# A change to a kernel

A Trainium2 kernel in Tile for eight cores. Each change is traced through the code before it is run; then its result is given, and at the end why.

## The inputs

From the reference program:

~~~python
D_MODEL = 1024
BATCH = 1
SEQ = 512
DEPTH = 2
N_EVEN = (DEPTH + 1) // 2
N_ODD = DEPTH // 2
D_A = D_MODEL // 2
D_B = D_MODEL // 2
CONV_A = 31
CONV_B = 3
D_IN_EVEN = 2 * D_A + 3 * D_B
D_RNN = D_MODEL
RNN_BLOCK = 256
RNN_HEADS = D_RNN // RNN_BLOCK
CONV_C = 4
LRU_C = 8.0
N_EXPERTS = 16
N_EXPERT_GROUPS = 4
EXPERTS_PER_GROUP = N_EXPERTS // N_EXPERT_GROUPS
TOP_K = 2
D_EXPERT = D_MODEL
MOE_BLOCK = 128
LN_EPS = 1e-5
ALPHA = (2.0 * DEPTH) ** 0.25
BETA = (8.0 * DEPTH) ** -0.25
kernel_name = "hybrid_conformer_shortconv_rglru_grouped_moe_deepnorm"
_drawn_inputs = setup_float32
def setup_float32(seed: int = 0) -> dict:
    key = jax.random.key(0)
    ks = jax.random.split(key, 26)
    nrm = lambda k, shape, s: jax.random.normal(k, shape, jnp.float32) * s
    a0 = jax.random.uniform(ks[19], (N_ODD, D_RNN), jnp.float32, 0.9, 0.999)
    s0 = a0 ** (1.0 / LRU_C)
    lam = jnp.log(s0) - jnp.log1p(-s0)
    return {
        "x": nrm(ks[0], (BATCH, SEQ, D_MODEL), 1.0),
        "ln1_g": 1.0 + nrm(ks[1], (DEPTH, D_MODEL), 0.02),
        "ln1_b": nrm(ks[2], (DEPTH, D_MODEL), 0.02),
        "ln2_g": 1.0 + nrm(ks[3], (DEPTH, D_MODEL), 0.02),
        "ln2_b": nrm(ks[4], (DEPTH, D_MODEL), 0.02),
        "even_w_in": nrm(ks[5], (N_EVEN, D_MODEL, D_IN_EVEN), D_MODEL ** -0.5),
        "even_a_dw": nrm(ks[6], (N_EVEN, CONV_A, D_A), CONV_A ** -0.5),
        "even_a_dw_b": nrm(ks[7], (N_EVEN, D_A), 0.02),
        "even_a_ln_g": 1.0 + nrm(ks[8], (N_EVEN, D_A), 0.02),
        "even_a_ln_b": nrm(ks[9], (N_EVEN, D_A), 0.02),
        "even_b_dw": nrm(ks[10], (N_EVEN, CONV_B, D_B), CONV_B ** -0.5),
        "even_w_out": nrm(ks[11], (N_EVEN, D_A + D_B, D_MODEL), BETA * (D_A + D_B) ** -0.5),
        "odd_w_in": nrm(ks[12], (N_ODD, D_MODEL, 2 * D_RNN), D_MODEL ** -0.5),
        "odd_c_dw": nrm(ks[13], (N_ODD, CONV_C, D_RNN), CONV_C ** -0.5),
        "odd_c_dw_b": nrm(ks[14], (N_ODD, D_RNN), 0.02),
        "odd_w_gate_a": nrm(ks[15], (N_ODD, RNN_HEADS, RNN_BLOCK, RNN_BLOCK), RNN_BLOCK ** -0.5),
        "odd_b_gate_a": nrm(ks[16], (N_ODD, RNN_HEADS, RNN_BLOCK), 0.02),
        "odd_w_gate_x": nrm(ks[17], (N_ODD, RNN_HEADS, RNN_BLOCK, RNN_BLOCK), RNN_BLOCK ** -0.5),
        "odd_b_gate_x": nrm(ks[18], (N_ODD, RNN_HEADS, RNN_BLOCK), 0.02),
        "odd_lam": lam,
        "odd_w_out": nrm(ks[20], (N_ODD, D_RNN, D_MODEL), BETA * D_RNN ** -0.5),
        "w_router": nrm(ks[21], (D_MODEL, N_EXPERTS), D_MODEL ** -0.5),
        "b_router": nrm(ks[22], (N_EXPERTS,), 0.01),
        "moe_w1": nrm(ks[23], (DEPTH, N_EXPERTS, D_MODEL, D_EXPERT), D_MODEL ** -0.5),
        "moe_w3": nrm(ks[24], (DEPTH, N_EXPERTS, D_MODEL, D_EXPERT), D_MODEL ** -0.5),
        "moe_w2": nrm(ks[25], (DEPTH, N_EXPERTS, D_EXPERT, D_MODEL), BETA * D_EXPERT ** -0.5),
    }
def setup_float32(seed=0):
    import zlib
    import numpy as np
    out = dict(_drawn_inputs(seed))
    spreads = {}
    factors = {'even_a_ln_g': 3.03, 'even_a_ln_b': 4.335, 'odd_b_gate_a': 32.962, 'odd_b_gate_x': 8.0}
    for name, (base, spread) in spreads.items():
        noise = np.random.default_rng([zlib.crc32(name.encode()), seed]).standard_normal(out[name].shape)
        drawn = base * np.exp(spread * noise) if base else spread * noise
        out[name] = __import__('jax').numpy.asarray(drawn.astype(out[name].dtype))
    for name, factor in factors.items():
        out[name] = (out[name] * factor).astype(out[name].dtype)
    return out
def setup_inputs():
    return {k: jnp.asarray(v).astype(jnp.bfloat16) for k, v in setup_float32(0).items()}
~~~

## The kernel

This version passes the check below.

~~~python
import numpy as np
import ml_dtypes
import concourse.bass as bass
from concourse import mybir
BF = mybir.dt.bfloat16
F32 = mybir.dt.float32
AF = mybir.ActivationFunctionType
ALU = mybir.AluOpType
AX = mybir.AxisListType
GROUP = [list(range(8))]
ALPHA = float((2.0 * 2) ** 0.25)
EPS = 1e-5
P = 128
CAP = 128
IN_W = 289
W0 = 67
OWN = 64
def input_shard_spec():
    c = ("core_a", "core_b", "hbm")
    g = ("core_a", "core_b")
    return {
        "even_a_dw": (None, None, g),
        "even_a_dw_b": (None, g),
        "even_b_dw": (None, None, g),
        "moe_w1": (None, c, None, None),
        "moe_w3": (None, c, None, None),
        "moe_w2": (None, c, None, None),
    }
def _tables():
    eye = np.eye(P, dtype=np.float32)
    tri = (np.arange(P)[:, None] < np.arange(P)[None, :]).astype(np.float32)
    iota = np.broadcast_to(np.arange(P, dtype=np.float32)[None, :], (P, P))
    one = np.ones((P, P), np.float32)
    consts = np.concatenate([eye, 0.5 * eye, one, one / 1024.0, one / 512.0, tri, iota], axis=1)
    core = np.zeros((8, P, 16), np.float32)
    for c in range(8):
        core[c, :, 9] = c % 2
        if c > 0:
            core[c, :, c - 1] = 1.0
            core[c, :, 8] = 1.0
    bf = ml_dtypes.bfloat16
    return consts.astype(bf), core.reshape(8 * P, 16)
def kernel(tc, ins, outs):
    from contextlib import ExitStack
    nc = tc.nc
    with ExitStack() as ctx:
        ctx.enter_context(tc.manual_schedule())
        _body(ctx, tc, nc, ins, outs[0])
def _body(ctx, tc, nc, ins, out):
    pool = ctx.enter_context(tc.sbuf_pool(name="one", bufs=1))
    wpool = ctx.enter_context(tc.sbuf_pool(name="w", bufs=11))
    fpool = ctx.enter_context(tc.sbuf_pool(name="f", bufs=12))
    bpool = ctx.enter_context(tc.sbuf_pool(name="b", bufs=7))
    spool = ctx.enter_context(tc.sbuf_pool(name="s", bufs=2))
    pspool = ctx.enter_context(tc.psum_pool(name="ps", bufs=8))
    def ps(shape=(P, 512), dt=F32):
        return pspool.tile(list(shape), dt, tag="ps", name="ps")
    def ft(shape=(P, 8, W0), dt=F32):
        return fpool.tile(list(shape), dt, tag="f", name="ft")
    def bt(shape=(P, 8, W0)):
        return bpool.tile(list(shape), BF, tag="b", name="bt")
    def small(shape, dt=F32, tag=None):
        return spool.tile(list(shape), dt, tag=tag or "s%d" % int(np.prod(shape[1:])), name="sm")
    def bc(ap, shape, axis=1):
        return ap.unsqueeze(axis).to_broadcast(list(shape))
    consts_np, core_np = _tables()
    consts_d = nc.inline_tensor(consts_np, name="consts_tab")
    core_d = nc.inline_tensor(core_np, name="core_tab")
    x = ins["x"]
    xw_all = wpool.tile([P, 4, 1024], BF, tag="w", name="xw")
    xw, xw2 = xw_all[:, 0:3], xw_all[:, 3]
    winA = wpool.tile([P, 4, 8, P], BF, tag="w", name="winA")
    diagA = wpool.tile([P, 31, P], BF, tag="w", name="diagA")
    xT_all = wpool.tile([P, 8, IN_W + P], BF, tag="w", name="xT")
    xT, winB = xT_all[:, :, 0:IN_W], xT_all[:, :, IN_W:IN_W + P]
    coret = pool.tile([P, 16], F32, name="coret")
    consts = pool.tile([P, 7 * P], BF, name="consts")
    prm = pool.tile([P, P], BF, name="prm")
    adw = pool.tile([P, P], BF, name="adw")
    nc.sync.dma_start(out=adw[0:31, :], in_=ins["even_a_dw"][0])
    nc.scalar.dma_start(out=consts[:], in_=consts_d[:, :])
    ident, half, ones, ones1k, ones512, tri, iota = (consts[:, i * P:(i + 1) * P] for i in range(7))
    nc.sync.dma_start(out=adw[31:34, :], in_=ins["even_b_dw"][0])
    nc.sync.dma_start(out=adw[34:35, :], in_=ins["even_a_dw_b"][:, :])
    sp_pid = nc.sync.partition_id()
    sp_g, sp_h = sp_pid // 2, sp_pid % 2
    act_pid = nc.scalar.partition_id()
    dve_pid = nc.vector.partition_id()
    dve_h, own_h = dve_pid % 2, dve_pid // 4
    nc.sync.dma_start(out=xw[:, 1, :], in_=x[0, bass.ds(sp_h * 256, P), :])
    nc.sync.dma_start(out=xw[:, 2, :], in_=x[0, bass.ds(sp_h * 256 + P, P), :])
    nc.sync.dma_start(out=xw[64:128, 0, :], in_=x[0, bass.ds(((sp_h + 1) % 2) * 256 + 192, 64), :])
    nc.scalar.dma_start(out=coret[:], in_=core_d[bass.ds(act_pid * P, P), :])
    win0 = ins["even_w_in"][0].rearrange("(k p) n -> p k n", p=P)
    wsec = {}
    for i, (nm, c0) in enumerate((("ag", 512), ("av", 0), ("bc", 1536), ("bx", 2048), ("bb", 1024))):
        wsec[nm] = winA[:, i] if i < 4 else winB
        nc.sync.dma_start(out=wsec[nm], in_=win0[:, :, bass.ds(sp_g * P + c0, P)])
    nc.scalar.dma_start(out=xw2[64:128, :], in_=x[0, bass.ds(act_pid * 64, 64), :])
    nc.scalar.dma_start(out=xw2[0:64, :], in_=x[0, bass.ds(((act_pid + 7) % 8) * 64, 64), :])
    row = 0
    prow = {}
    for nm in ("even_a_ln_g", "even_a_ln_b", "ln1_g", "ln1_b", "ln2_g", "ln2_b", "odd_lam"):
        n = int(np.prod(ins[nm].shape)) // P
        prow[nm] = row
        nc.gpsimd.dma_start(out=prm[row:row + n, :], in_=ins[nm][:, :].rearrange("l (k p) -> (l k) p", p=P))
        row += n
    prow["odd_c_dw"] = row
    nc.gpsimd.dma_start(out=prm[row:row + 32, :], in_=ins["odd_c_dw"][0].rearrange("t (k p) -> (t k) p", p=P))
    row += 32
    wr = pool.tile([P, 8, 16], BF, name="wr")
    nc.gpsimd.dma_start(out=wr[:], in_=ins["w_router"][:, :].rearrange("(k p) n -> p k n", p=P))
    brow = pool.tile([1, 3 * 1024 + 16], BF, name="brow")
    nc.gpsimd.dma_start(out=brow[0:1, 3072:3088], in_=ins["b_router"][:].rearrange("(o n) -> o n", o=1))
    nc.gpsimd.dma_start(out=brow[0:1, 0:1024], in_=ins["odd_c_dw_b"][:, :])
    nc.gpsimd.dma_start(out=brow[0:1, 1024:2048], in_=ins["odd_b_gate_a"][:, :, :].rearrange("o h j -> o (h j)"))
    nc.gpsimd.dma_start(out=brow[0:1, 2048:3072], in_=ins["odd_b_gate_x"][:, :, :].rearrange("o h j -> o (h j)"))
    epst = pool.tile([P, 2], F32, name="epst")
    nc.vector.memset(epst[:, 0:1], EPS)
    nc.vector.memset(epst[:, 1:2], 1e-30)
    dmy = pool.tile([P, 2], F32, name="dmy")
    nc.vector.memset(dmy[:], 1.0)
    def table(fn):
        nc.scalar.activation(dmy[:, 0:1], dmy[:, 1:2], fn)
    table(AF.Tanh)
    NSLOT = 11
    pending = []
    state = {"free": NSLOT, "tiles": {}}
    def plan(key, src, c0):
        pending.append((key, src, c0))
    def pump(n, after=None):
        for _ in range(min(n, len(pending))):
            key, src, c0 = pending.pop(0)
            state["free"] -= 1
            assert state["free"] >= 0
            if src is None:
                t = wpool.tile([P, 16, 256], BF, tag="w", name="wg")
                if after is not None:
                    nc.vector.tensor_copy(t[0:1, 0, 0:1], after)
                    nc.vector.tensor_copy(t[0:1, 8, 0:1], after)
                nc.sync.dma_start(out=t[:, 0:8, :], in_=ins["odd_w_gate_a"][0].rearrange("h (k p) j -> p (h k) j", p=P))
                nc.sync.dma_start(out=t[:, 8:16, :], in_=ins["odd_w_gate_x"][0].rearrange("h (k p) j -> p (h k) j", p=P))
            else:
                t = wpool.tile([P, 8, 512], BF, tag="w", name="wt")
                if after is not None:
                    nc.vector.tensor_copy(t[0:1, 0, 0:1], after)
                nc.sync.dma_start(out=t[:], in_=src.rearrange("(k p) n -> p k n", p=P)[:, :, c0:c0 + 512])
            state["tiles"][key] = t
    def wget(key):
        return state["tiles"][key]
    def wfree(n):
        state["free"] += n
    def plan_moe(l):
        for e in range(2):
            w1, w3, w2 = (ins[n][l, e] for n in ("moe_w1", "moe_w3", "moe_w2"))
            for h in range(2):
                plan((l, e, "w1", h), w1, h * 512)
                plan((l, e, "w3", h), w3, h * 512)
            for h in range(2):
                plan((l, e, "w2", h), w2, h * 512)
    state["free"] -= 4
    for h in range(2):
        plan(("wo0", h), ins["even_w_out"][0], h * 512)
    plan_moe(0)
    win1 = ins["odd_w_in"][0]
    for h in range(2):
        plan(("wx", h), win1, 1024 + h * 512)
    plan("wg", None, 0)
    for h in range(2):
        plan(("wy", h), win1, h * 512)
    for h in range(2):
        plan(("wo1", h), ins["odd_w_out"][0], h * 512)
    plan_moe(1)
    pump(4)
    prmT = pool.tile([P, P], F32, name="prmT")
    adwT = pool.tile([P, 35], F32, name="adwT")
    pt = ps((P, 35))
    nc.tensor.matmul(pt[:], lhsT=adw[0:35, :], rhs=ident[0:35, 0:35], start=True, stop=True)
    nc.vector.tensor_copy(adwT[:], pt[:])
    diagB = pool.tile([P, 3, P], BF, name="diagB")
    for k in range(3):
        nc.vector.tensor_scalar(diagB[:, k, :], ident, scalar1=adwT[:, 31 + k:32 + k], scalar2=None, op0=ALU.mult)
    identm = pool.tile([P, P], BF, name="identm")
    for k in range(31):
        col = adwT[:, k:k + 1]
        if k % 3 == 2:
            nc.scalar.activation(diagA[:, k, :], half, AF.Copy, scale=col)
        else:
            nc.vector.tensor_scalar(diagA[:, k, :], half, scalar1=col, scalar2=None, op0=ALU.mult)
    nc.vector.tensor_scalar(identm[:], ident, scalar1=coret[:, 9:10], scalar2=None, op0=ALU.mult)
    def pcol(nm, i):
        return prmT[:, prow[nm] + i:prow[nm] + i + 1]
    def load_prmT():
        pt2 = ps((P, row))
        nc.tensor.matmul(pt2[:], lhsT=prm[0:row, :], rhs=ident[0:row, 0:row], start=True, stop=True)
        nc.vector.tensor_copy(prmT[:, 0:row], pt2[:])
    diagC = pool.tile([P, 32, P], BF, name="diagC")
    def build_diagC():
        for i in range(32):
            nc.gpsimd.tensor_scalar(diagC[:, i, :], ident, scalar1=pcol("odd_c_dw", i), scalar2=None, op0=ALU.mult)
    spl = pool.tile([P, 8], F32, name="spl")
    def softplus():
        lamc = prmT[:, prow["odd_lam"]:prow["odd_lam"] + 8]
        s0, s1 = small((P, 8), tag="sp0"), small((P, 8), tag="sp1")
        nc.vector.tensor_scalar(s0[:], lamc, scalar1=-1.0, scalar2=None, op0=ALU.mult)
        nc.vector.tensor_tensor(s1[:], s0[:], lamc, op=ALU.max)
        nc.vector.tensor_scalar(s0[:], s0[:], scalar1=0.0, scalar2=None, op0=ALU.max)
        nc.scalar.activation(s1[:], s1[:], AF.Exp, scale=-1.0)
        nc.scalar.activation(s1[:], s1[:], AF.Ln, bias=1.0)
        nc.vector.tensor_tensor(spl[:], s0[:], s1[:], op=ALU.add)
        nc.vector.tensor_scalar(spl[:], spl[:], scalar1=-4.0, scalar2=None, op0=ALU.mult)
    def stats_tail(pm, n):
        mean = small((P, n), tag="st0")
        msq = small((P, n), tag="st1")
        nc.scalar.activation(msq[:], pm[:, 0, :], AF.Square)
        nc.vector.tensor_copy(mean[:], pm[:, 0, :])
        var = small((P, n), tag="st2")
        nc.vector.scalar_tensor_tensor(var[:], in0=pm[:, 1, :], scalar=EPS, in1=msq[:], op0=ALU.add, op1=ALU.subtract)
        std = small((P, n), tag="st3")
        nc.scalar.activation(std[:], var[:], AF.Sqrt)
        return mean, std
    def normalize(z, y, pm, nk, n):
        mean, std = stats_tail(pm, n)
        nc.vector.tensor_tensor(z[:], y[:], bc(mean[:], (P, nk, n)), op=ALU.subtract)
        rstd = small((P, n), tag="st4")
        nc.vector.reciprocal(rstd[:], std[:])
        return rstd
    def layer_norm(xb, halves, off, n, poff, g, b, l, then):
        y, ysq, ybf = ft((P, 8, n)), bt((P, 8, n)), bt((P, 8, n))
        pm = ps((P, 2, n))
        sls = [slice(h * 4, h * 4 + 4) for h in range(2)]
        for h, sl in enumerate(sls):
            nc.vector.scalar_tensor_tensor(y[:, sl, :], in0=xb[:, sl, off:off + n], scalar=ALPHA,
                                           in1=halves[h][:, :, poff:poff + n], op0=ALU.mult, op1=ALU.add)
            nc.scalar.activation(ysq[:, sl, :], y[:, sl, :], AF.Square)
            nc.vector.tensor_copy(ybf[:, sl, :], y[:, sl, :])
        for r, src in enumerate((ybf, ysq)):
            for k in range(8):
                nc.tensor.matmul(pm[:, r, :], lhsT=ones1k, rhs=src[:, k, :], start=(k == 0), stop=(k == 7))
        z, o = ft((P, 8, n)), ft((P, 8, n))
        rstd = normalize(z, y, pm, 8, n)
        then()
        for h, sl in enumerate(sls):
            nc.vector.tensor_tensor(z[:, sl, :], z[:, sl, :], bc(rstd[:], (P, 4, n)), op=ALU.mult)
            for k in range(h * 4, h * 4 + 4):
                gg, bb = pcol(g, l * 8 + k), pcol(b, l * 8 + k)
                if k in (0, 1, 4):
                    nc.scalar.activation(o[:, k, :], z[:, k, :], AF.Identity, scale=gg, bias=bb)
                else:
                    nc.vector.tensor_scalar(o[:, k, :], z[:, k, :], scalar1=gg, scalar2=bb, op0=ALU.mult, op1=ALU.add)
        return o
    every = pool.tile([P, 4, 1024], BF, name="every")
    everyg = pool.tile([P, 4, 16], BF, name="everyg")
    AGPAT = "R (p a) f -> S (R p) a f"
    AGSZ = {"p": 16, "a": 4}
    wrf = pool.tile([P, 8, 16], F32, name="wrf")
    def to_tokens(src_bf, off):
        pt = ps((64, 1024), BF)
        for k in range(8):
            nc.tensor.transpose(pt[:, k * P:(k + 1) * P], src_bf[:, k, off:off + 64], ident)
        return pt
    def route_logits(xf, off):
        pl = ps((64, 16))
        for k in range(8):
            nc.tensor.matmul(pl[:], lhsT=xf[:, k, off:off + 64], rhs=wrf[:, k, :], start=(k == 0), stop=False)
        nc.tensor.matmul(pl[:], lhsT=ones[0:1, 0:64], rhs=brow[0:1, 3072:3088], start=False, stop=True)
        return pl
    def route(pl):
        nmx = small((64, 1), tag="r1")
        nc.vector.tensor_reduce(nmx[:], pl[:], axis=AX.X, op=ALU.max, negate=True)
        e = small((64, 4, 4), tag="r16a")
        nc.scalar.activation(e[:].rearrange("p a b -> p (a b)"), pl[:], AF.Exp, bias=nmx[:])
        m1 = small((64, 4), tag="r4a")
        nc.vector.tensor_reduce(m1[:], e[:], axis=AX.X, op=ALU.max)
        eq = small((64, 4, 4), tag="r16b")
        m1b = bc(m1[:], (64, 4, 4), 2)
        nc.vector.tensor_tensor(eq[:], e[:], m1b, op=ALU.is_equal)
        e2 = small((64, 4, 4), tag="r16c")
        nc.vector.scalar_tensor_tensor(e2[:], in0=eq[:], scalar=-4.0, in1=e[:], op0=ALU.mult, op1=ALU.add)
        m2 = small((64, 4), tag="r4b")
        nc.vector.tensor_reduce(m2[:], e2[:], axis=AX.X, op=ALU.max)
        gs = small((64, 4), tag="r4c")
        nc.vector.tensor_tensor(gs[:], m1[:], m2[:], op=ALU.add)
        gm = small((64, 1), tag="r1b")
        nc.vector.tensor_reduce(gm[:], gs[:], axis=AX.X, op=ALU.max)
        rg = small((64, 1), tag="r1c")
        nc.vector.reciprocal(rg[:], gm[:])
        gsel = small((64, 4), tag="r4d")
        nc.vector.tensor_scalar(gsel[:], gs[:], scalar1=gm[:], scalar2=rg[:], op0=ALU.is_equal, op1=ALU.mult)
        ge = small((64, 4, 4), tag="r16d")
        nc.vector.tensor_tensor(ge[:], e[:], bc(m2[:], (64, 4, 4), 2), op=ALU.is_ge)
        nc.vector.tensor_tensor(ge[:], ge[:], e[:], op=ALU.mult)
        gmine = small((64, 16), BF, tag="gm")
        nc.vector.tensor_tensor(gmine[:].rearrange("p (a b) -> p a b", a=4), ge[:], bc(gsel[:], (64, 4, 4), 2), op=ALU.mult)
        return gmine
    def gather_tokens(xf, off):
        pl = route_logits(xf, off)
        hi = bt((P, 8, 64))
        for h in range(2):
            nc.vector.tensor_copy(hi[:, h * 4:h * 4 + 4, :], xf[:, h * 4:h * 4 + 4, off:off + 64])
        pt = to_tokens(hi, 0)
        gmine = route(pl)
        mine = small((64, 1024), BF, tag="mine")
        nc.scalar.copy(mine[:, 0:512], pt[:, 0:512])
        nc.scalar.copy(mine[:, 512:1024], pt[:, 512:1024])
        table(AF.Silu)
        with tc.collective(replica_groups=GROUP, shared_outs=[every[:], everyg[:]], sems=2) as cc:
            s0, s1 = cc.sems
            i0 = cc.remote_dma_broadcast_einops(every[:], mine[:], remote_sem=s0, repeat=AGPAT, sizes=AGSZ)
            i1 = cc.remote_dma_broadcast_einops(everyg[:], gmine[:], remote_sem=s1, repeat=AGPAT, sizes=AGSZ)
            cc.wait_inc(s0, i0, acquire=[every[:]])
            cc.wait_inc(s1, i1, acquire=[everyg[:]])
    a2a_src = pool.tile([P, 2, 8, 4, W0], BF, name="a2a_src")
    a2a_dst = pool.tile([P, 2, 8, 4 * W0], BF, name="a2a_dst")
    nc.gpsimd.memset(a2a_src[:, :, 0], 0.0)
    def moe(l, npump):
        g2 = small((P, 4, 2), tag="g2")
        nc.vector.tensor_copy(g2[:], everyg[:, :, bass.ds(dve_pid * 2, 2)])
        m2 = small((P, 4, 2), BF, tag="m2")
        mf = small((P, 4, 2), tag="mf")
        nc.vector.tensor_scalar(mf[:], g2[:], scalar1=0.0, scalar2=None, op0=ALU.is_gt)
        nc.vector.tensor_copy(m2[:], mf[:])
        pp = ps((P, 4, 2))
        nc.tensor.matmul(pp[:], lhsT=tri, rhs=m2[:], start=True, stop=False)
        for s in (1, 2, 3):
            nc.tensor.matmul(pp[:, s:4, :], lhsT=ones, rhs=m2[:, 0:4 - s, :], start=False, stop=(s == 3))
        pos = small((P, 4, 2), tag="pos")
        nc.vector.tensor_copy(pos[:], pp[:])
        gbf = small((P, 4, 2), BF, tag="gbf")
        pms = []
        for e in range(2):
            pm = small((P, 4, CAP), BF, tag="pm")
            for a in range(4):
                nc.vector.tensor_scalar(pm[:, a, :], iota[:, 0:CAP], scalar1=pos[:, a, e:e + 1], scalar2=mf[:, a, e:e + 1],
                                        op0=ALU.is_equal, op1=ALU.mult)
            pms.append(pm)
        nc.vector.tensor_copy(gbf[:], g2[:])
        xgs, pts, ys, gsls = [], [], [], []
        for e in range(2):
            pm = pms[e]
            xg = bt((P, 8, CAP))
            for h in range(2):
                pg = ps((P, 4, CAP))
                for k in range(4):
                    for a in range(4):
                        nc.tensor.matmul(pg[:, k, :], lhsT=every[:, a, (h * 4 + k) * P:(h * 4 + k + 1) * P], rhs=pm[:, a, :],
                                         start=(a == 0), stop=(a == 3))
                if h == 0:
                    nc.vector.tensor_copy(xg[:, 0:4, :], pg[:])
                else:
                    nc.scalar.copy(xg[:, 4:8, :], pg[:])
            xgs.append(xg)
        for e in range(2):
            pm = pms[e]
            ptp = ps((P, 4, P), BF)
            for a in range(4):
                nc.tensor.transpose(ptp[:, a, :], pm[:, a, :], ident)
            pt = small((P, P, 4), BF, tag="pt")
            nc.vector.tensor_copy(pt[:].rearrange("s q a -> s a q"), ptp[:])
            pts.append(pt)
            pgt = ps((P, 1))
            for a in range(4):
                nc.tensor.matmul(pgt[:], lhsT=pm[:, a, :], rhs=gbf[:, a, e:e + 1], start=(a == 0), stop=(a == 3))
            gsl = small((P, 1), tag="gsl")
            nc.vector.tensor_copy(gsl[:], pgt[:])
            gsls.append(gsl)
        for e in range(2):
            xg, gsl = xgs[e], gsls[e]
            hT = bt((P, 8, CAP))
            for h in range(2):
                p1, p3 = ps((P, 4, CAP)), ps((P, 4, CAP))
                for pt_, wt in ((p1, wget((l, e, "w1", h))), (p3, wget((l, e, "w3", h)))):
                    for j in range(4):
                        for k in range(8):
                            nc.tensor.matmul(pt_[:, j, :], lhsT=wt[:, k, j * P:(j + 1) * P], rhs=xg[:, k, :],
                                             start=(k == 0), stop=(k == 7))
                wfree(2)
                pump(npump.get((e, h), 0))
                sl = ft((P, 4, CAP))
                nc.scalar.activation(sl[:], p1[:], AF.Silu)
                nc.vector.tensor_tensor(hT[:, h * 4:h * 4 + 4, :], sl[:], p3[:], op=ALU.mult)
            if e == 1:
                table(AF.Sqrt)
            y = small((P, 1024), BF, tag="y")
            pys = [ps((P, 512)), ps((P, 512))]
            for kk in range(2):
                for h in range(2):
                    for k in range(kk * 4, kk * 4 + 4):
                        nc.tensor.matmul(pys[h][:], lhsT=hT[:, k, :], rhs=wget((l, e, "w2", h))[:, k, :], start=(k == 0), stop=(k == 7))
            wfree(2)
            nc.vector.tensor_scalar(y[:, 0:512], pys[0][:], scalar1=gsl[:], scalar2=None, op0=ALU.mult)
            nc.scalar.activation(y[:, 512:1024], pys[1][:], AF.Copy, scale=gsl[:])
            ys.append(y)
        pcs = {}
        def combine(k, e):
            if e == 0:
                pcs[k] = ps((P, 512))
            nc.tensor.matmul(pcs[k][:], lhsT=ys[e][:, k * P:(k + 1) * P], rhs=pts[e][:].rearrange("s q a -> s (q a)"),
                             start=(e == 0), stop=(e == 1))
        for k in range(4):
            combine(k, 0)
        for h in range(2):
            for k in range(h * 4, h * 4 + 4):
                if h:
                    combine(k, 0)
                combine(k, 1)
                pv = pcs[k][:].rearrange("p (s t) -> p s t", t=64)
                if k % 2 == 0:
                    nc.vector.tensor_copy(a2a_src[:, h, :, k - h * 4, 3:W0], pv)
                else:
                    nc.scalar.copy(a2a_src[:, h, :, k - h * 4, 3:W0], pv)
            if l == 0:
                nc.vector.tensor_copy(a2a_src[:, h, 1:8, :, 0:3], a2a_src[:, h, 0:7, :, 64:67])
        with tc.collective(replica_groups=GROUP, shared_outs=[a2a_dst[:]], sems=2) as cc:
            incs = [cc.remote_dma_broadcast_einops(a2a_dst[:, h], a2a_src[:, h].rearrange("p s k t -> p s (k t)"),
                                                   remote_sem=cc.sems[h], rearrange="R p S f -> S p R f") for h in range(2)]
            for h in range(2):
                cc.wait_inc(cc.sems[h], incs[h], acquire=[a2a_dst[:, h]])
        halves = []
        for h in range(2):
            pr = ps((P, 4, W0))
            for r in range(8):
                nc.tensor.matmul(pr[:], lhsT=ident, rhs=a2a_dst[:, h, r, :].rearrange("p (k t) -> p k t", t=W0),
                                 start=(r == 0), stop=(r == 7))
            halves.append(pr)
        pump(npump.get("sum", 0), after=a2a_dst[0:1, 1, 0, 0:1])
        return halves
    for k in range(8):
        px = ps((P, IN_W))
        for i, c0, n, rhs in ((1, 33, P, ident), (2, 33 + P, P, ident), (0, 0, 33, identm[:, 95:128])):
            nc.tensor.matmul(px[:, c0:c0 + n], lhsT=xw[64 * (i == 0):P, i, k * P:(k + 1) * P], rhs=rhs[64 * (i == 0):P, :], start=True, stop=True)
        if k % 2 == 0:
            nc.vector.tensor_copy(xT[:, k, :], px[:])
        else:
            nc.scalar.copy(xT[:, k, :], px[:])
    def section(nm):
        pu = ps((P, IN_W))
        for k in range(8):
            nc.tensor.matmul(pu[:], lhsT=wsec[nm][:, k, :], rhs=xT[:, k, :], start=(k == 0), stop=(k == 7))
        return pu
    def windows(ap2d, off):
        v = ap2d[:, off:off + W0]
        return bass.AP(v.tensor, v.offset, [list(v.ap[0]), [64, 4], [1, W0]])
    m_src = pool.tile([P, 8, 2, W0], BF, name="m_src")
    m_dst = pool.tile([P, 8, 2 * W0], BF, name="m_dst")
    nc.gpsimd.memset(m_src[:], 0.0)
    pag = section("ag")
    tg = ft((P, IN_W))
    nc.scalar.activation(tg[:], pag[:], AF.Tanh, scale=0.5)
    pav = section("av")
    a2 = pool.tile([P, IN_W], BF, name="a2")
    nc.vector.scalar_tensor_tensor(a2[:], in0=tg[:], scalar=1.0, in1=pav[:], op0=ALU.add, op1=ALU.mult)
    pbc = section("bc")
    bcs = ft((P, IN_W))
    nc.scalar.copy(bcs[:], pbc[:])
    pbx = section("bx")
    bp = pool.tile([P, IN_W], BF, name="bp")
    nc.vector.tensor_tensor(bp[:], bcs[:], pbx[:], op=ALU.mult)
    pbb = section("bb")
    load_prmT()
    nc.vector.tensor_copy(wrf[:], wr[:])
    pcb = ps((P, 4, W0))
    for k in range(3):
        nc.tensor.matmul(pcb[:], lhsT=diagB[:, k, :], rhs=windows(bp, 28 + k), start=(k == 0), stop=(k == 2))
    cb = ft((P, 4, W0))
    nc.scalar.copy(cb[:], pcb[:])
    bbo = bt((P, 4, W0))
    nc.vector.tensor_tensor(bbo[:], cb[:], windows(pbb, 30), op=ALU.mult)
    nc.vector.tensor_copy(m_src[:, bass.ds(dve_h * 4, 4), 1, :], bbo[:])
    table(AF.Sqrt)
    pa = ps((P, 4, W0))
    for k in range(31):
        nc.tensor.matmul(pa[:], lhsT=diagA[:, k, :], rhs=windows(a2, k), start=(k == 0), stop=(k == 30))
    wfree(4)
    nc.vector.tensor_scalar(m_src[:, bass.ds(dve_h * 4, 4), 0, :], pa[:], scalar1=adwT[:, 34:35], scalar2=None, op0=ALU.add)
    with tc.collective(replica_groups=GROUP, shared_outs=[m_dst[:]], sems=1) as cc:
        (s0,) = cc.sems
        i0 = cc.remote_dma_broadcast_einops(m_dst[:], m_src[:].rearrange("p s k t -> p s (k t)"), remote_sem=s0,
                                            rearrange="R p S f -> S p R f")
        cc.wait_inc(s0, i0, acquire=[m_dst[:]])
    xo = pool.tile([P, 8, W0], BF, name="xo")
    for h in range(2):
        px = ps((P, 4, W0))
        for k in range(4):
            kk = h * 4 + k
            nc.tensor.matmul(px[:, k, :], lhsT=xw2[:, kk * P:(kk + 1) * P], rhs=ident[:, 61:128], start=True, stop=True)
        nc.scalar.copy(xo[:, h * 4:h * 4 + 4, :], px[:])
    build_diagC()
    cat = pool.tile([P, 8, W0], BF, name="cat")
    md = m_dst[:].rearrange("p (g h) (k t) -> p h k g t", h=2, k=2)
    araw = bt((P, 4, W0))
    nc.vector.tensor_copy(araw[:], md[:, bass.ds(own_h, 1), 0].rearrange("p o g t -> p (o g) t"))
    nc.vector.tensor_copy(cat[:, 4:8, :], md[:, bass.ds(own_h, 1), 1].rearrange("p o g t -> p (o g) t"))
    pump(5, after=m_dst[0:1, 0, 0:1])
    asq = bt((P, 4, W0))
    nc.scalar.activation(asq[:], araw[:], AF.Square)
    pm = ps((P, 2, W0))
    for r, src in enumerate((araw, asq)):
        for k in range(4):
            nc.tensor.matmul(pm[:, r, :], lhsT=ones512, rhs=src[:, k, :], start=(k == 0), stop=(k == 3))
    za = ft((P, 4, W0))
    rstd = normalize(za, araw, pm, 4, W0)
    table(AF.Silu)
    nc.vector.tensor_tensor(za[:], za[:], bc(rstd[:], (P, 4, W0)), op=ALU.mult)
    for j in range(4):
        nc.scalar.activation(cat[:, j, :], za[:, j, :], AF.Silu, scale=pcol("even_a_ln_g", j), bias=pcol("even_a_ln_b", j))
    table(AF.Sqrt)
    halves = []
    for h in range(2):
        po = ps((P, 4, W0))
        for j in range(4):
            for i, k in enumerate((4, 5, 6, 7, 0, 1, 2, 3)):
                nc.tensor.matmul(po[:, j, :], lhsT=wget(("wo0", h))[:, k, j * P:(j + 1) * P], rhs=cat[:, k, :], start=(i == 0), stop=(i == 7))
        wfree(1)
        halves.append(po)
    x1 = layer_norm(xo, halves, 0, W0, 0, "ln1_g", "ln1_b", 0, lambda: table(AF.Exp))
    gather_tokens(x1, 3)
    pump(4, after=every[0:1, 0, 0:1])
    softplus()
    table(AF.Silu)
    halves = moe(0, {(0, 0): 2, (0, 1): 1, "sum": 5})
    x2 = layer_norm(x1, halves, 0, W0, 0, "ln2_g", "ln2_b", 0, lambda: table(AF.Tanh))
    x2b = bt((P, 8, W0))
    for h in range(2):
        sl = slice(h * 4, h * 4 + 4)
        nc.vector.tensor_copy(x2b[:, sl, 3:W0], x2[:, sl, 3:W0])
        nc.vector.tensor_scalar(x2b[:, sl, 0:3], x2[:, sl, 0:3], scalar1=coret[:, 8:9], scalar2=None, op0=ALU.mult)
    HS = (P, 4, OWN)
    xr, xcb = bt((P, 8, W0)), bt((P, 8, OWN))
    xcf, la, av, th, a2v, ix, bv, hl, ac, gl, y2 = (ft((P, 8, OWN)) for _ in range(11))
    a0 = pool.tile([P, 8, OWN], F32, name="a0")
    nc.gpsimd.memset(a0[:], 0.0)
    py = ps((P, 8, OWN))
    cmine = pool.tile([P, 16], F32, name="cmine")
    fl = "p k t -> p (k t)"
    def project(h):
        pu = ps((P, 4, W0))
        for j in range(4):
            for k in range(8):
                nc.tensor.matmul(pu[:, j, :], lhsT=wget(("wx", h))[:, k, j * P:(j + 1) * P], rhs=x2b[:, k, :], start=(k == 0), stop=(k == 7))
        wfree(1)
        nc.scalar.copy(xr[:, h * 4:h * 4 + 4, :], pu[:])
    def gates(h):
        sl = slice(h * 4, h * 4 + 4)
        pc = ps(HS)
        for j in range(4):
            jj = h * 4 + j
            for k in range(4):
                nc.tensor.matmul(pc[:, j, :], lhsT=diagC[:, k * 8 + jj, :], rhs=xr[:, jj, k:k + OWN], start=(k == 0), stop=False)
            nc.tensor.matmul(pc[:, j, :], lhsT=brow[0:1, jj * P:(jj + 1) * P], rhs=ones[0:1, 0:OWN], start=False, stop=True)
        nc.vector.tensor_copy(xcb[:, sl, :], pc[:])
        nc.scalar.copy(xcf[:, sl, :], pc[:])
        out_ = []
        for gi in range(2):
            pg = ps(HS)
            for hd in range(2):
                for jt in range(2):
                    j = hd * 2 + jt
                    for kt in range(2):
                        c = h * 4 + hd * 2 + kt
                        nc.tensor.matmul(pg[:, j, :], lhsT=wget("wg")[:, gi * 8 + c, jt * P:(jt + 1) * P], rhs=xcb[:, c, :],
                                         start=(kt == 0), stop=False)
                    o = 1024 + gi * 1024 + (h * 4 + j) * P
                    nc.tensor.matmul(pg[:, j, :], lhsT=brow[0:1, o:o + P], rhs=ones[0:1, 0:OWN], start=False, stop=True)
            out_.append(pg)
        return out_
    def branch_y(h):
        for j in range(4):
            for k in range(8):
                nc.tensor.matmul(py[:, h * 4 + j, :], lhsT=wget(("wy", h))[:, k, j * P:(j + 1) * P], rhs=x2b[:, k, 3:W0], start=(k == 0), stop=(k == 7))
        wfree(1)
    def recur1(h, pg):
        sl = slice(h * 4, h * 4 + 4)
        nc.scalar.activation(th[:, sl, :], pg[0][:], AF.Tanh, scale=0.5)
        nc.scalar.activation(ix[:, sl, :], pg[1][:], AF.Tanh, scale=0.5)
        nc.vector.scalar_tensor_tensor(la[:, sl, :], in0=th[:, sl, :], scalar=1.0, in1=bc(spl[:, sl], HS, 2), op0=ALU.add, op1=ALU.mult)
        nc.scalar.activation(th[:, sl, :], la[:, sl, :], AF.Tanh, scale=-1.0)
        nc.scalar.activation(av[:, sl, :], la[:, sl, :], AF.Exp)
        nc.scalar.activation(a2v[:, sl, :], av[:, sl, :], AF.Square)
        nc.vector.scalar_tensor_tensor(ix[:, sl, :], in0=ix[:, sl, :], scalar=1.0, in1=xcf[:, sl, :], op0=ALU.add, op1=ALU.mult)
        nc.vector.tensor_copy(a0[:, sl, 0:1], av[:, sl, 0:1])
        nc.vector.scalar_tensor_tensor(th[:, sl, :], in0=a2v[:, sl, :], scalar=1.0, in1=th[:, sl, :], op0=ALU.add, op1=ALU.mult)
        nc.vector.memset(av[:, sl, 0:1], 0.0)
    def recur2(h):
        sl = slice(h * 4, h * 4 + 4)
        nc.scalar.activation(th[:, sl, :], th[:, sl, :], AF.Sqrt, scale=0.25, bias=epst[:, 1:2])
        nc.vector.tensor_tensor_scan(ac[:, sl, :].rearrange(fl), av[:, sl, :].rearrange(fl), a0[:, sl, :].rearrange(fl), initial=0.0,
                                     op0=ALU.mult, op1=ALU.add)
        nc.vector.tensor_tensor(bv[:, sl, :], ix[:, sl, :], th[:, sl, :], op=ALU.mult)
        nc.vector.tensor_tensor_scan(hl[:, sl, :].rearrange(fl), av[:, sl, :].rearrange(fl), bv[:, sl, :].rearrange(fl), initial=0.0,
                                     op0=ALU.mult, op1=ALU.add)
        nc.vector.tensor_copy(cmine[:, h * 4:h * 4 + 4], ac[:, sl, OWN - 1])
        nc.vector.tensor_copy(cmine[:, 8 + h * 4:12 + h * 4], hl[:, sl, OWN - 1])
    project(0)
    project(1)
    pg0 = gates(0)
    recur1(0, pg0)
    pg1 = gates(1)
    wfree(1)
    recur1(1, pg1)
    branch_y(0)
    branch_y(1)
    table(AF.Sqrt)
    recur2(0)
    recur2(1)
    call = pool.tile([P, 8, 16], F32, name="call")
    with tc.collective(replica_groups=GROUP, shared_outs=[call[:]], sems=1) as cc:
        (s0_,) = cc.sems
        i0 = cc.remote_dma_broadcast_einops(call[:], cmine[:], remote_sem=s0_, repeat="R p f -> S p R f")
        cc.wait_inc(s0_, i0, acquire=[call[:]])
    nc.scalar.activation(y2[:], py[:], AF.Square)
    table(AF.Tanh)
    nc.vector.tensor_scalar(y2[:], y2[:], scalar1=0.044715, scalar2=1.0, op0=ALU.mult, op1=ALU.add)
    nc.vector.tensor_tensor(y2[:], y2[:], py[:], op=ALU.mult)
    nc.scalar.activation(y2[:], y2[:], AF.Tanh, scale=0.7978845608028654)
    table(AF.Sqrt)
    nc.vector.scalar_tensor_tensor(gl[:], in0=y2[:], scalar=1.0, in1=py[:], op0=ALU.add, op1=ALU.mult)
    ca, ch = small((P, 8, 8), tag="ca"), small((P, 8, 8), tag="ch")
    nc.vector.tensor_copy(ca[:].rearrange("p k r -> p r k"), call[:, :, 0:8])
    nc.vector.memset(ca[:, :, 0:1], 0.0)
    nc.vector.tensor_copy(ch[:].rearrange("p k r -> p r k"), call[:, :, 8:16])
    cs = small((P, 8, 8), tag="cs")
    nc.vector.tensor_tensor_scan(cs[:].rearrange(fl), ca[:].rearrange(fl), ch[:].rearrange(fl), initial=0.0, op0=ALU.mult, op1=ALU.add)
    nc.vector.tensor_tensor(cs[:], cs[:], bc(coret[:, 0:8], (P, 8, 8)), op=ALU.mult)
    hin = small((P, 8), tag="hin")
    nc.vector.tensor_reduce(hin[:], cs[:], axis=AX.X, op=ALU.add)
    ob = bt((P, 8, OWN))
    for h in range(2):
        sl = slice(h * 4, h * 4 + 4)
        for k in range(h * 4, h * 4 + 4):
            nc.vector.scalar_tensor_tensor(hl[:, k, :], in0=ac[:, k, :], scalar=hin[:, k:k + 1], in1=hl[:, k, :], op0=ALU.mult, op1=ALU.add)
        nc.vector.scalar_tensor_tensor(ob[:, sl, :], in0=gl[:, sl, :], scalar=0.5, in1=hl[:, sl, :], op0=ALU.mult, op1=ALU.mult)
    pump(6, after=call[0:1, 0, 0:1])
    halves = [ps((P, 4, OWN)), ps((P, 4, OWN))]
    for h in range(2):
        for j in range(4):
            for k in range(8):
                nc.tensor.matmul(halves[h][:, j, :], lhsT=wget(("wo1", h))[:, k, j * P:(j + 1) * P], rhs=ob[:, k, :], start=(k == 0), stop=(k == 7))
        wfree(1)
    x3 = layer_norm(x2, halves, 3, OWN, 0, "ln1_g", "ln1_b", 1, lambda: table(AF.Exp))
    gather_tokens(x3, 0)
    pump(5, after=every[0:1, 0, 0:1])
    halves = moe(1, {(0, 0): 1})
    x4 = layer_norm(x3, halves, 0, OWN, 3, "ln2_g", "ln2_b", 1, lambda: None)
    x4b = bt((P, 8, OWN))
    for h in range(2):
        nc.vector.tensor_copy(x4b[:, h * 4:h * 4 + 4, :], x4[:, h * 4:h * 4 + 4, :])
    pt = to_tokens(x4b, 0)
    mine = small((64, 1024), BF, tag="mine")
    nc.vector.tensor_copy(mine[:, 0:512], pt[:, 0:512])
    nc.scalar.copy(mine[:, 512:1024], pt[:, 512:1024])
    fin = pool.tile([P, 4, 1024], BF, name="fin")
    with tc.collective(replica_groups=GROUP, shared_outs=[fin[:]], sems=1) as cc:
        (s0_,) = cc.sems
        i0 = cc.remote_dma_broadcast_einops(fin[:], mine[:], remote_sem=s0_, repeat=AGPAT, sizes=AGSZ)
        cc.wait_inc(s0_, i0, acquire=[fin[:]])
    nc.sync.dma_start(out=out[0].rearrange("(q a) f -> q a f", a=4), in_=fin[:])
~~~

## The check

Each version is built for the chip and then run in the instruction-level simulator with its race detector on. The run must end, and the outputs must be finite and agree with the reference within bounds. A version can fail by a data race, a semaphore race, a deadlock, NaN or inf, wrong values, a read of memory that it has not written, or a refusal by the build. The simulator fills memory that was never written with NaN and refuses most reads of bytes that still belong to an earlier tile. Tile gives a tile its slot at its first write; tiles of one tag take their slots in the order in which the code first writes them, while other ready work may be reordered; a deadlock over slots is found when the kernel is built. The race detector takes semaphore waits and drains, with what follows from them, as order. Queue order serves between TensorE's matmuls and transposes, except in the row-tile case below; on another engine it does not order a compute instruction's write after an earlier compute instruction's read, whatever the distance. It also counts as data races, when nothing orders them, two engines on one PSUM bank and 32-partition quadrant, reads included; two matmuls from different row tiles of one tiling mode into one bank and quadrant; and two Pool instructions in which different Q7 cores both read or both write the same 16 partitions, the cores being counted from each operand's start partition. A wait on an engine's compute instruction covers its earlier compute instructions. Most reads of SBUF or PSUM bytes last written under another tensor's name are refused, padding included.

## Change 1, to the kernel above

~~~diff
--- before.py
+++ after.py
@@ -71,8 +71,8 @@
     xw, xw2 = xw_all[:, 0:3], xw_all[:, 3]
     winA = wpool.tile([P, 4, 8, P], BF, tag="w", name="winA")
     diagA = wpool.tile([P, 31, P], BF, tag="w", name="diagA")
-    xT_all = wpool.tile([P, 8, IN_W + P], BF, tag="w", name="xT")
-    xT, winB = xT_all[:, :, 0:IN_W], xT_all[:, :, IN_W:IN_W + P]
+    xT = wpool.tile([P, 8, IN_W], BF, tag="w", name="xT")
+    winB = spool.tile([P, 8, P], BF, tag="mine", name="winB")
     coret = pool.tile([P, 16], F32, name="coret")
     consts = pool.tile([P, 7 * P], BF, name="consts")
     prm = pool.tile([P, P], BF, name="prm")
@@ -94,7 +94,7 @@
     win0 = ins["even_w_in"][0].rearrange("(k p) n -> p k n", p=P)
     wsec = {}
     for i, (nm, c0) in enumerate((("ag", 512), ("av", 0), ("bc", 1536), ("bx", 2048), ("bb", 1024))):
-        wsec[nm] = winA[:, i] if i < 4 else winB
+        wsec[nm] = winA[:, i] if i < 4 else winB[:]
         nc.sync.dma_start(out=wsec[nm], in_=win0[:, :, bass.ds(sp_g * P + c0, P)])
     nc.scalar.dma_start(out=xw2[64:128, :], in_=x[0, bass.ds(act_pid * 64, 64), :])
     nc.scalar.dma_start(out=xw2[0:64, :], in_=x[0, bass.ds(((act_pid + 7) % 8) * 64, 64), :])
@@ -172,6 +172,8 @@
         plan(("wo1", h), ins["odd_w_out"][0], h * 512)
     plan_moe(1)
     pump(4)
+    for _ in range(8):
+        nc.vector.memset(ps()[:], 0.0)
     prmT = pool.tile([P, P], F32, name="prmT")
     adwT = pool.tile([P, 35], F32, name="adwT")
     pt = ps((P, 35))
@@ -303,6 +305,8 @@
         mine = small((64, 1024), BF, tag="mine")
         nc.scalar.copy(mine[:, 0:512], pt[:, 0:512])
         nc.scalar.copy(mine[:, 512:1024], pt[:, 512:1024])
+        if off:
+            softplus()
         table(AF.Silu)
         with tc.collective(replica_groups=GROUP, shared_outs=[every[:], everyg[:]], sems=2) as cc:
             s0, s1 = cc.sems
@@ -324,8 +328,13 @@
         nc.tensor.matmul(pp[:], lhsT=tri, rhs=m2[:], start=True, stop=False)
         for s in (1, 2, 3):
             nc.tensor.matmul(pp[:, s:4, :], lhsT=ones, rhs=m2[:, 0:4 - s, :], start=False, stop=(s == 3))
+        pn = ps((P, 2))
+        for a in range(4):
+            nc.tensor.matmul(pn[:], lhsT=ones, rhs=m2[:, a, :], start=(a == 0), stop=(a == 3))
         pos = small((P, 4, 2), tag="pos")
         nc.vector.tensor_copy(pos[:], pp[:])
+        cnt = small((P, 2), mybir.dt.int32, tag="cnt")
+        nc.vector.tensor_scalar(cnt[:], pn[:], scalar1=8.0, scalar2=float(CAP), op0=ALU.max, op1=ALU.min)
         gbf = small((P, 4, 2), BF, tag="gbf")
         pms = []
         for e in range(2):
@@ -335,6 +344,10 @@
                                         op0=ALU.is_equal, op1=ALU.mult)
             pms.append(pm)
         nc.vector.tensor_copy(gbf[:], g2[:])
+        for e in range(2):
+            n_e = nc.tensor.value_load(cnt[0:1, e:e + 1], min_val=8, max_val=CAP)
+            nc.tensor.move_shape([nc.tensor.shape_register(e)], [[(1, n_e)]])
+        nreg = [nc.tensor.shape_register(e) for e in range(2)]
         xgs, pts, ys, gsls = [], [], [], []
         for e in range(2):
             pm = pms[e]
@@ -372,7 +385,8 @@
                 for pt_, wt in ((p1, wget((l, e, "w1", h))), (p3, wget((l, e, "w3", h)))):
                     for j in range(4):
                         for k in range(8):
-                            nc.tensor.matmul(pt_[:, j, :], lhsT=wt[:, k, j * P:(j + 1) * P], rhs=xg[:, k, :],
+                            nc.tensor.matmul(pt_[:, j, :].shape_from_register(nreg[e]), lhsT=wt[:, k, j * P:(j + 1) * P],
+                                             rhs=xg[:, k, :].shape_from_register(nreg[e]),
                                              start=(k == 0), stop=(k == 7))
                 wfree(2)
                 pump(npump.get((e, h), 0))
@@ -516,9 +530,7 @@
     x1 = layer_norm(xo, halves, 0, W0, 0, "ln1_g", "ln1_b", 0, lambda: table(AF.Exp))
     gather_tokens(x1, 3)
     pump(4, after=every[0:1, 0, 0:1])
-    softplus()
-    table(AF.Silu)
-    halves = moe(0, {(0, 0): 2, (0, 1): 1, "sum": 5})
+    halves = moe(0, {(0, 0): 2, (0, 1): 2, (1, 0): 2, "sum": 6})
     x2 = layer_norm(x1, halves, 0, W0, 0, "ln2_g", "ln2_b", 0, lambda: table(AF.Tanh))
     x2b = bt((P, 8, W0))
     for h in range(2):
@@ -593,6 +605,7 @@
         nc.vector.tensor_copy(cmine[:, 8 + h * 4:12 + h * 4], hl[:, sl, OWN - 1])
     project(0)
     project(1)
+    pump(2)
     pg0 = gates(0)
     recur1(0, pg0)
     pg1 = gates(1)
@@ -630,7 +643,7 @@
         for k in range(h * 4, h * 4 + 4):
             nc.vector.scalar_tensor_tensor(hl[:, k, :], in0=ac[:, k, :], scalar=hin[:, k:k + 1], in1=hl[:, k, :], op0=ALU.mult, op1=ALU.add)
         nc.vector.scalar_tensor_tensor(ob[:, sl, :], in0=gl[:, sl, :], scalar=0.5, in1=hl[:, sl, :], op0=ALU.mult, op1=ALU.mult)
-    pump(6, after=call[0:1, 0, 0:1])
+    pump(3, after=call[0:1, 0, 0:1])
     halves = [ps((P, 4, OWN)), ps((P, 4, OWN))]
     for h in range(2):
         for j in range(4):
@@ -639,7 +652,7 @@
         wfree(1)
     x3 = layer_norm(x2, halves, 3, OWN, 0, "ln1_g", "ln1_b", 1, lambda: table(AF.Exp))
     gather_tokens(x3, 0)
-    pump(5, after=every[0:1, 0, 0:1])
+    pump(2, after=every[0:1, 0, 0:1])
     halves = moe(1, {(0, 0): 1})
     x4 = layer_norm(x3, halves, 0, OWN, 3, "ln2_g", "ln2_b", 1, lambda: None)
     x4b = bt((P, 8, OWN))
~~~

### Trace

1. Hunks in order.
- `xT` becomes its own "w" tile, `[P, 8, 289]`. `winB` becomes an spool tile under tag "mine", and `wsec` takes `winB[:]`.
- Eight `nc.vector.memset(ps()[:], 0.0)` go over tag "ps" (8 banks).
- `softplus()` moves into `gather_tokens` under `if off:`.
- `moe` gains a PSUM tile `pn` and an int32 tile `cnt` (tag "cnt").
- Two `value_load`/`move_shape` pairs on the tensor queue fill shape registers 0 and 1.
- The w1/w3 matmuls take output and moving shapes from a register.
- Pump counts change: `(0,1)` 1 to 2, `(1,0)` new at 2, "sum" 5 to 6, a new `pump(2)` after `project(1)`, 6 to 3, 5 to 2.

2. Can `winB` share the "mine" slots? `[P,8,128]` BF is 8*128*2 = 2048 bytes per partition, and `small((64, 1024), BF, tag="mine")` is also 2048. The tag does not grow. The tiles are `winB`, two `mine` tiles from `gather_tokens` and the final `mine`. `winB` is last read by `section("bb")`, long before the second `mine`. Each `mine` writes 64 rows in two halves, and the broadcast reads exactly those rows. The 2048-byte size and the full write of each `mine` close it.

3. Does `xT` in its own tile keep its reads covered? `px` is filled at columns 33..160, 161..288 and 0..32, then copied whole into `xT[:, k, :]` for k = 0..7. `section` reads only those columns. Covered.

4. Space: the new tag `cnt` is 8 bytes, padded to 32, times two buffers: 64 bytes.
- The "one" tiles sum to 63264 bytes.
- "w" is 11*8192 = 90112, "f" is 12*2144 = 25728, and "b" is 7*2048 = 14336.
- The "s" tags sum to 9184 each, so 18368 for two.
- The total is 211808, against about 208 KiB = 212992 usable. It fits by about 1,000 bytes.

5. Weight slots by hand. `state["free"]` starts at 11 - 4 = 7.
- `pump(4)` leaves 3, `wfree(4)` gives 7, `pump(5)` leaves 2, two wo0 frees give 4, and `pump(4)` leaves 0.
- moe(0): (0,0) +2-2 = 0. (0,1) +2-2 = 0. w2 +2 = 2. (1,0) +2-2 = 2. (1,1) +2 = 4. w2 +2 = 6. "sum" takes 6, leaving 0.
- The two wx frees give 2 and the new `pump(2)` leaves 0. wg and wy free 3, and `pump(3)` leaves 0. wo1 frees 2, and `pump(2)` leaves 0. moe(1) (0,0): +2-1.
- Pumped in all: 4+5+4+2+2+2+6+2+3+2+1 = 33. Planned: 2+12+2+1+2+2+12 = 33. The assertion holds and every key exists before its `wget`: "wg" is the second tile pumped at (0,1), and "w2" of layer 1 expert 0 comes from the new `pump(2)`.

6. Could a pumped write wait on a later reader? With `xT` first written after `diagA`, the first-write order changes. At each pump, however, the readers of the slots counted as free stand earlier in the code. For "sum", the six freed tiles were read by matmuls already issued. No cycle appears.

7. Does `softplus()` still precede its use? `gather_tokens(x1, 3)` has off = 3 and runs it; `gather_tokens(x3, 0)` does not. `spl` is first read in `recur1`, and `prmT` was loaded by `load_prmT()`. The `table(AF.Silu)` after it leaves the Silu set loaded for moe. Order holds.

8. Are the count and registers sound? `pn` sums `ones` times `m2[:, a, :]` over a = 0..3, so every partition holds each expert's token total. `max 8, min 128` lands in int32 `cnt`. `value_load` reads `cnt[0:1, e:e+1]` with matching bounds. Slots fill from position 0 because `tri` is an exclusive prefix, so the tokens sit in columns 0..n-1. Register e is set before the matmuls on the same queue that use it. The Trainium skill does not say how a shape register is loaded; the printed values are consistent.

9. What do the shortened matmuls leave? Take 512 tokens, two choices each, over 16 experts: the mean is 64 per expert. With n = 64, the output `pt_[:, j, :].shape_from_register(nreg[e])` writes columns 0..63 of each 128-column block, for j = 0..3. Columns 64..127 of each block in `p1` and `p3` get no write. The PSUM page of the Trainium skill says a starting matmul clears written-bits, not data, so those bytes keep what stood there before.

10. Who reads them? `nc.scalar.activation(sl[:], p1[:], AF.Silu)` reads all of `p1`: `[P, 4, 128]`, the tail included. The multiply reads all of `p3[:]`. Are those bytes written under the name of `p1` or `p3` before? No: each is a fresh `ps((P, 4, CAP))`, and its only writers are the matmuls of step 9.

11. Do the eight memsets close it? They write `ps()` tiles of their own, near the start. At best they replace never-written NaN with zeros in every bank. They are not writes under `p1` or `p3`. Between them and the `p1` and `p3` of moe(0) the banks also carry `px`, `pu`, `pa`, `po`, `pt`, `pl`, `pp`, `pg` and others, whose leftovers are what stands in the tail. The check refuses most reads of bytes last written under another tensor's name, padding included.

12. Would the values matter otherwise? Tail rows of `y` are multiplied by `gsl`, which is zero there because `pm` has no one in those columns, and `pts` is zero there as well. Finite leftovers would vanish, so the design is numerically harmless. The refusal falls at the read, before that masking.

13. Could the tail be empty? Only if n = 128 for the expert. An expert that full in every one of the 8 cores' two slots would need 2048 assignments against 1024. So at least half the experts, and most likely nearly all, leave a tail.

14. The other places: `pn` is one more short-lived bank, copied out through `cnt`. The four j groups in a bank open one after another, so a later start spoils no open sum.

15. Weighing: slots, space, ordering and `softplus` close. The full reads of `p1[:]` and `p3[:]` in moe(0) meet bytes that earlier PSUM tiles wrote, on any schedule with n below 128. Forecast: a refused read of another tile's bytes at the Silu activation. The remaining doubt is whether the simulator counts a register-shaped write as covering the full tile.

Verdict before the run: it reads memory that it has not written, or goes out of bounds (chance of passing: 30 in 100).

### Result

The version read memory that it had not written, or went out of bounds.

~~~text
concourse.bass_interp.WorkerFailure: Worker process crashed during simulation: 1 (exit code 1), 2 (exit code 1), 3 (exit code 1), 4 (exit code 1), 5 (exit code 1), 6 (exit code 1), 7 (exit code 1), 8 (exit code 1)
Worker 1 raised RuntimeError: Attempt to read data for psum tensor ps_834 (id: 44) accessed memory that's potentially conflicting with
- ps_732 (line 57, id: 36)
(The other workers' errors are in this exception's `raised`, and on stderr.)
~~~

## Trying a fix

Steps 9 to 11 found it: ps_834 is likely a p1 tile, read whole by the Silu, and ps_732 an earlier ps tile in that bank; line 57 is likely ps(). Both p1 and p3 need full writes under their own names before the shortened matmuls.

~~~diff
--- before.py
+++ after.py
@@ -383,4 +383,6 @@
             for h in range(2):
                 p1, p3 = ps((P, 4, CAP)), ps((P, 4, CAP))
+                nc.vector.memset(p1[:], 0.0)
+                nc.vector.memset(p3[:], 0.0)
                 for pt_, wt in ((p1, wget((l, e, "w1", h))), (p3, wget((l, e, "w3", h)))):
                     for j in range(4):
~~~

Each memset gives all 512 columns to p1 or p3 before the matmuls replace the heads, so tails read as zero and hT stays finite. No tile or pump is added, first-write order stays p1 then p3, and every earlier bank reader stands earlier in the code, so no slot cycle appears. The remaining risk is a hidden second fault, such as how register-shaped accesses are ordered or checked, or a fault in the changed weight schedule. Chance of passing: 77 in 100.

The patched version passed the check.

The pass confirms the cause: with `p1` and `p3` wholly written under their own names, the reads are accepted, and the registers, pumps and `softplus()` order pass too. The patched version was not run on a chip. The patch cures the fault with defined zero tails. The matmuls now wait for the memsets on Vector. Clearing columns 8 to 127 of each block would be enough, since `cnt` is at least 8; that form was not run. The eight early memsets stay, untested alone.

## Why change 1 failed

The rule, from the check: most reads of bytes last written under another tensor's name are refused. Before the change, full-width `pt_[:, j, :]` writes protected the reads.

Without the repair only the checker objects. The PSUM page of the Trainium skill says unwritten bytes keep old data; here that is finite, and `gsl` and `pts` are zero in the tail, so it drops out (chip not run).

The trace in hindsight. The forecast was right, and steps 9 to 11 decided it. The refusal and the pass of the patched version settle the doubt of step 15: a register-shaped write does not count as covering the full tile. Recounted and standing: 211808 bytes with about 1,000 spare, 33 tiles pumped against 33 planned, 1024 choices against 2048 places. Step 15 names the Silu read, which the message does not confirm. The register loading that step 8 took as consistent also went through in the patched version.

To carry over. When a matmul's output width comes from a register, compare every later read of that PSUM tile with the columns actually written under that tile's name. A memset of the same bank through another tile does not count.
